# A change to a kernel

A Trainium2 kernel in Tile. Each change is traced through the code before it is run; then its result is given, and at the end why.

## The inputs

From the reference program:

~~~python
D_MODEL = 1024
BATCH = 1
SEQ = 256
DEPTH = 2
D_FF = 4 * D_MODEL
NORM_EPS = 1e-6
N_EVEN = (DEPTH + 1) // 2
N_ODD = DEPTH // 2
GDN_HEADS = 8
GDN_HEAD_DIM = 64
GDN_WIDTH = GDN_HEADS * GDN_HEAD_DIM
GDN_CONV = 4
GDN_CHUNK = 64
SC_WIDTH = D_MODEL - GDN_WIDTH
SC_CONV = 3
EVEN_IN = 4 * GDN_WIDTH + 2 * GDN_HEADS + 3 * SC_WIDTH
NSA_HEADS = 16
NSA_HEAD_DIM = D_MODEL // NSA_HEADS
NSA_KV_GROUPS = 4
NSA_HPG = NSA_HEADS // NSA_KV_GROUPS
NSA_KV_WIDTH = NSA_KV_GROUPS * NSA_HEAD_DIM
CMP_BLOCK = 32
CMP_STRIDE = 16
CMP_HIDDEN = 256
SEL_BLOCK = 64
N_SELECT = 16
WINDOW = 512
Q_BLOCK = 128
ODD_IN = NSA_HEADS * NSA_HEAD_DIM + 6 * NSA_KV_WIDTH + 3 * NSA_HEADS
ROPE_THETA = 500000.0
ROPE_DIM = NSA_HEAD_DIM // 4
kernel_name = 'hybrid_gdn_shortconv_nsa_trunk'
_drawn_inputs = setup_inputs
def setup_inputs(seed: int = 0) -> dict:
    key = jax.random.key(seed)
    ks = jax.random.split(key, 24)
    f32 = jnp.float32
    def nrm(k, shape, scale):
        return jax.random.normal(k, shape, f32) * scale
    def gain(k, shape):
        return 1.0 + 0.01 * jax.random.normal(k, shape, f32)
    dt = jnp.exp(jax.random.uniform(ks[9], (N_EVEN, GDN_HEADS), f32, math.log(1e-3), math.log(0.1)))
    return {
        'x': nrm(ks[0], (BATCH, SEQ, D_MODEL), 1.0),
        'mix_norm': gain(ks[1], (DEPTH, D_MODEL)),
        'mlp_norm': gain(ks[2], (DEPTH, D_MODEL)),
        'w_up': nrm(ks[3], (DEPTH, D_MODEL, D_FF), D_MODEL ** -0.5),
        'w_down': nrm(ks[4], (DEPTH, D_FF, D_MODEL), D_FF ** -0.5),
        'final_norm': gain(ks[5], (D_MODEL,)),
        'ev_w_in': nrm(ks[6], (N_EVEN, D_MODEL, EVEN_IN), D_MODEL ** -0.5),
        'ev_qkv_conv': nrm(ks[7], (N_EVEN, GDN_CONV, 3 * GDN_WIDTH), GDN_CONV ** -0.5),
        'ev_a_log': jnp.log(jax.random.uniform(ks[8], (N_EVEN, GDN_HEADS), f32, 1.0, 16.0)),
        'ev_dt_bias': dt + jnp.log(-jnp.expm1(-dt)),
        'ev_o_norm': gain(ks[10], (N_EVEN, GDN_HEAD_DIM)),
        'ev_sc_conv': nrm(ks[11], (N_EVEN, SC_CONV, SC_WIDTH), SC_CONV ** -0.5),
        'ev_w_out': nrm(ks[12], (N_EVEN, GDN_WIDTH + SC_WIDTH, D_MODEL), D_MODEL ** -0.5),
        'od_w_in': nrm(ks[13], (N_ODD, D_MODEL, ODD_IN), D_MODEL ** -0.5),
        'od_cmp_pos': nrm(ks[14], (N_ODD, CMP_BLOCK, NSA_HEAD_DIM), 0.1),
        'od_cmp_k_w1': nrm(ks[15], (N_ODD, CMP_BLOCK * NSA_HEAD_DIM, CMP_HIDDEN), (CMP_BLOCK * NSA_HEAD_DIM) ** -0.5),
        'od_cmp_k_w2': nrm(ks[16], (N_ODD, CMP_HIDDEN, NSA_HEAD_DIM), CMP_HIDDEN ** -0.5),
        'od_cmp_v_w1': nrm(ks[17], (N_ODD, CMP_BLOCK * NSA_HEAD_DIM, CMP_HIDDEN), (CMP_BLOCK * NSA_HEAD_DIM) ** -0.5),
        'od_cmp_v_w2': nrm(ks[18], (N_ODD, CMP_HIDDEN, NSA_HEAD_DIM), CMP_HIDDEN ** -0.5),
        'od_w_out': nrm(ks[19], (N_ODD, NSA_HEADS * NSA_HEAD_DIM, D_MODEL), D_MODEL ** -0.5),
    }
def setup_inputs(seed=0):
    import zlib
    import numpy as np
    out = dict(_drawn_inputs(seed))
    spreads = {}
    factors = {'mix_norm': 11.58,
     'mlp_norm': 155.218,
     'final_norm': 157.98,
     'ev_o_norm': 200.0,
     'od_cmp_pos': 200.0,
     'od_cmp_k_w1': 23.24,
     'od_cmp_k_w2': 23.472,
     'od_w_in': 7.627,
     'od_cmp_v_w1': 8.0,
     'od_cmp_v_w2': 8.0,
     'od_w_out': 7.572}
    for name, (base, spread) in spreads.items():
        noise = np.random.default_rng([zlib.crc32(name.encode()), seed]).standard_normal(out[name].shape)
        drawn = base * np.exp(spread * noise) if base else spread * noise
        out[name] = jnp.asarray(drawn.astype(out[name].dtype))
    for name, factor in factors.items():
        out[name] = (out[name] * factor).astype(out[name].dtype)
    return out
~~~

## The kernel

This version passes the check below. Parts that the changes do not touch are left out, as marked.

~~~python
from contextlib import ExitStack
import numpy as np
import concourse.bass as bass
import concourse.bacc as bacc
import concourse.tile as tile
from concourse import mybir
from concourse.bass_utils import run_bass_kernel_spmd
F32 = mybir.dt.float32
F32R = mybir.dt.float32r
BF16 = mybir.dt.bfloat16
I32 = mybir.dt.int32
AF = mybir.ActivationFunctionType
OP = mybir.AluOpType
AX = mybir.AxisListType
PSUM = bass.MemoryType.PSUM
D = 1024
T = 256
KT = D // 128
# ... lines 19 to 21 left out
CH = 4096
UN = 1024
# ... lines 24 to 26 left out
STORE, GST = (0, 2, 4, 6, 8), (2,)
# ... lines 28 to 34 left out
TICK, BUSY = 10240 / 3, 1500.0
MAIN, SPLIT, SHARE, LIMIT, FLOOR, CAP, SPARE = 9, 0.5, 0.5, 300, -1500.0, 4000.0, 1
ORDER1 = ('kk', 'q0', 'kc', 'vg', 'cmp', 'q1', 'wo')
def _fm(w, ko):
    a = w.reshape(KT, 128, 4, 128)
    a = a.transpose(1, 0, 2, 3) if ko else a.transpose(1, 2, 0, 3)
    return a.reshape(128, CH)
def _plan():
    w = UN, (1,) * 4
    l1 = []
    for k in ORDER1:
        l1 += {'vg': [(560, (1,) * 8)], 'cmp': [(0, (UN,) * 8)], 'wo': [w, w]}.get(k, [w])
    return [(UN // 2, FIRST), (528, (1,) * 8)] + [w] * 7 + [w] * 16 + l1 + [w] * 16
def _layout(i):
    ev = i['ev_w_in'][0]
    od = i['od_w_in'][0]
    chunks = []
    seg = lambda w, a, b: w[:, a:b]
    tok = lambda w: w.reshape(KT, 128, -1).transpose(1, 0, 2).reshape(128, -1)
    first = [_fm(seg(ev, 512, 1024), not TOK_FIRST)]
    first.append(tok(np.concatenate([seg(ev, 1536, 1792), seg(ev, 2048, 2056),
                                      seg(ev, 1792, 2048), seg(ev, 2056, 2064)], axis=1)))
    chunks.extend(first[::-1] if TOK_FIRST else first)
# ... lines 58 to 65 stand in the diff
            chunks.append(_fm(up[:, c * 512:(c + 1) * 512], c == 0))
        d4 = dn.reshape(32, 128, 8, 128).transpose(2, 1, 0, 3)
        for m in range(8):
            chunks.append(d4[m].reshape(128, CH))
    mlp(0)
    part = {'kc': [_fm(seg(od, 1024, 1536), ORDER1[0] == 'kc')]}
    ks, vs, kw, vw = [od[:, a:a + 256] for a in (1536, 1792, 2048, 2304)]
    kk = np.stack([ks.reshape(D, 2, 128), kw.reshape(D, 2, 128)], axis=2)
    part['kk'] = [_fm(kk.reshape(D, 512), ORDER1[0] == 'kk')]
    gl = od[:, 2560:].reshape(D, 4, 4, 3).transpose(0, 3, 2, 1).reshape(D, 48)
    vg = np.concatenate([vs, gl[:, :24], vw, gl[:, 24:]], axis=1)
    part['vg'] = [tok(vg)]
    part['cmp'] = [np.stack([i[n][0].reshape(16, 128, 256) for n in ('od_cmp_k_w1', 'od_cmp_v_w1')], axis=2)
                   .transpose(1, 0, 2, 3).reshape(128, 2 * CH)]
    q = od[:, :1024].reshape(D, 2, 2, 4, 64).transpose(0, 3, 1, 2, 4).reshape(D, 1024)
# ... lines 81 to 87 stand in the diff
    par = {}
    col = lambda v: v.reshape(-1, 128).T
    rep = lambda v: np.broadcast_to(v.reshape(1, -1), (128, v.size))
    par['wn'] = np.concatenate([col(v) for v in (i['mix_norm'][0], i['mlp_norm'][0], i['mix_norm'][1],
                                                 i['mlp_norm'][1], i['final_norm'])], axis=1)
    par['ident'] = np.eye(128)
    par['hsel'] = np.kron(np.eye(2), np.ones((64, 1)))
    par['taps'] = i['ev_qkv_conv'][0].reshape(4, 12, 128).transpose(2, 1, 0).reshape(128, 48)
# ... lines 96 to 101 left out
    par['lvl'] = np.concatenate([((b[:, None] // s) % 2 == 1) & (c[None, :] // s == b[:, None] // s - 1)
                                 for s in (1, 2, 4, 8, 16)], axis=1)
    par['i32'] = b[:, None] == c[None, :]
    par['onorm'] = rep(i['ev_o_norm'][0])
    par['sctap'] = i['ev_sc_conv'][0].reshape(3, 4, 128).transpose(2, 1, 0).reshape(128, 12)
# ... lines 107 to 109 left out
    one, zero = np.ones((48, T)), np.zeros((48, T))
# ... lines 111 to 117 left out
    for nm, k in (('w2k', 'od_cmp_k_w2'), ('w2v', 'od_cmp_v_w2')):
# ... lines 119 to 122 left out
    for k, v in par.items():
# ... lines 124 to 126 left out
        parts.append(v)
    xt = i['x'][0].reshape(T, KT, 128).transpose(2, 1, 0).reshape(128, KT * T)
    c32 = lambda a: np.ascontiguousarray(a, dtype=np.float32)
    flat = []
    for c, (n, split) in zip(chunks, _plan(), strict=True):
        for per in split:
            k = per * n or per
            flat.append(np.ravel(c[:, :k]))
            c = c[:, k:]
    return c32(np.concatenate(flat)), c32(xt), c32(np.concatenate(parts, axis=1)), off
class Order:
    OUT = {None: 0.0, 'PE': 175.0, 'V': 10.0, 'A': 10.0, 'G': 10.0, 'D': 1200.0}
    IN = {'PE': 43.0, 'V': 23.0, 'A': 23.0, 'G': 68.0, 'D': 60.0}
    OVER = {'PE': 0.0, 'V': 80.0, 'A': 95.0, 'G': 40.0, 'D': 0.0}
    def __init__(self, banks):
        self.free = {k: 1500.0 for k in self.IN}
# ... lines 143 to 149 stand in the diff
        c = self.cur
        if prio is None:
            prio = 1 if c is None or c.prio in (MAIN, SPLIT) else c.prio
        s = Stream(gen, prio, c)
        self.streams.append(s)
        self._next(s, None)
    def flag(self, name):
        self.flags.setdefault(name, self._now())
    def _now(self):
        c = self.cur
        return max(c.hold, c.t + self.OUT[c.last])
    def release(self, bank):
        self.banks.append((self._now(), self.held.pop(id(bank))[0]))
    def give(self, name):
        self.tokens[name].append(self._now())
    def _lag(self, s, eng):
        return 0.0 if eng == s.last else self.OUT[s.last] + self.IN[eng]
    def spend(self, eng, cost, cols=0.0, port=False):
        c = self.cur
        start = max(self.free[eng], c.hold + self.IN[eng], c.t + self._lag(c, eng))
        if eng == 'PE':
            tick = int(start / TICK)
            if self.cols.get(tick - 1, 0.0) < BUSY:
                cost *= 2
            self.cols[tick] = self.cols.get(tick, 0.0) + cols
            gap = min(start - self.free[eng], 3000.0)
            self.debt = min(max(FLOOR, self.debt + SHARE * 2.4 * (cost + gap) - cols), CAP)
        elif eng == 'G':
            start = max(start, self.port[2])
            self.port[:2] = start, start + cost
        elif port:
            if self.port[0] - cost < start < self.port[1]:
                start = self.port[1]
            self.port[2] = start + cost
# ... lines 184 to 189 stand in the diff
    def _next(self, s, value):
        prev, self.cur = self.cur, s
        try:
            s.want = s.gen.send(value)
        except StopIteration:
            self.streams.remove(s)
        self.cur = prev
    def _start(self, s):
        w = s.want
        if isinstance(w, str):
            return max(self.free[w], s.hold + self.IN[w], s.t + self._lag(s, w)), w
        if isinstance(w, dict):
            now = lambda e: max(self.free[e], s.hold + self.IN[e], s.t + self._lag(s, e))
            e = min(w, key=lambda e: now(e) + w[e])
            return now(e), e
        if w[0] == 'flag':
            at = self.flags.get(w[1])
        elif w[0] == 'bank':
            k = self.spare if s.prio == MAIN else 0
            at = sorted(self.banks)[k][0] if len(self.banks) > k else None
        else:
            at = min(self.tokens.setdefault(w[1], [0.0] * w[2]), default=None)
        return None if at is None else max(s.t, s.hold, at), at
    def run(self):
        while self.streams:
            best = None
            for i, s in enumerate(self.streams):
                t, at = self._start(s)
                prio = -1 if s.prio == MAIN and self.debt > self.limit else s.prio
                if t is not None:
                    key = t + (0.0 if isinstance(s.want, tuple) else YIELD[min(int(prio), 2)]), prio, i
                    if best is None or key < best[0]:
                        best = key, s, at
            assert best, [s.want for s in self.streams]
            _, s, at = best
            w, value = s.want, None
            if isinstance(w, (str, dict)):
                value = at
            else:
                s.hold = max(s.hold, at)
                if w[0] == 'bank':
                    slot = min(self.banks)
# ... lines 232 to 237 stand in the diff
class Stream:
    def __init__(self, gen, prio, parent):
        self.gen, self.prio, self.want = gen, prio, None
        self.t, self.last, self.hold = (parent.t, parent.last, parent.hold) if parent else (0.0, None, 0.0)
TABLES = {AF.Exp: ('e',), AF.Ln: ('l',), AF.Silu: ('s',), AF.Tanh: ('e', 's')}
class Timed:
    def __init__(self, order, name, eng):
        self.order, self.name, self.eng = order, name, eng
    def __getattr__(self, op):
        f = getattr(self.eng, op)
        def call(*a, **k):
            r = f(*a, **k)
            self.order.spend(self.name, *self.cost(op, a, k))
# ... lines 251 to 266 left out
    def other(self, op, a, k, aps, size):
# ... lines 268 to 288 left out
        need = TABLES.get(a[2] if op == 'activation' else None)
        swap = 0.0
        if need and self.order.table not in need:
            self.order.table, swap = need[0], 1283.0
        return (swap + (150 if aps[1].space == PSUM else 188) + 0.85 * n + 95 * isinstance(k.get('scale'), bass.AP)
                + 190 * ('accum_out' in k)),
# ... lines 295 to 301 stand in the diff
    with ExitStack() as ctx, tc.manual_schedule():
        _build(ctx, nc, tc, wts, xin, parin, out, off)
def view(bank, *shape):
    v = bank[:, :int(np.prod(shape))]
    names = "abcd"[:len(shape)]
    return v.rearrange("p (%s) -> p %s" % (" ".join(names), " ".join(names)), **dict(zip(names, shape)))
def _build(ctx, nc, tc, wts, xin, parin, out, off):
    e = Ctx()
    order = e.order = Order(8)
    V, A, PE, G = e.eng = [Timed(order, n, x) for n, x in (('V', nc.vector), ('A', nc.scalar), ('PE', nc.tensor),
                                                           ('G', nc.gpsimd))]
    e.nc, e.tc, e.off = nc, tc, off
    spawn, flag, release = order.spawn, order.flag, order.release
    pool = lambda name, bufs=1, **k: ctx.enter_context(tc.tile_pool(name=name, bufs=bufs, **k))
    const = pool("const")
    stage = pool("stage", SB)
    unitp = pool("unit")
    actp = pool("act", 1)
    tmp = e.tmp = pool("tmp", 2)
    psum = pool("ps", space=PSUM)
    order.get_bank = lambda i: psum.tile([128, 512], F32, name=f"b{i}")
    npar = off['rc'][0]
    par = const.tile([128, npar], F32, name="par")
# ... lines 325 to 335 stand in the diff
        b = yield BANK
        for _ in range(WARM):
            yield 'PE'
            PE.matmul(b, w[:, :128], w, start=True, stop=True)
        release(b)
    pieces, units, left, raw, place = [], [], [], [], []
    at = slot = 0
    for n, split in _plan():
        fits = 2 if 0 < n * max(split) <= UN // 2 else 1
        for j in range(len(split)):
            place.append((slot + j // fits, j % fits * (UN // 2)))
        slot = place[-1][0] + 1
        left += [0] * (slot - len(left))
        for per in split:
            if n:
                units += [(len(pieces), u * n, n) for u in range(per)]
            else:
                raw.append(len(pieces))
            left[place[len(pieces)][0]] += per
            pieces.append((at, per * n or per))
            at += 128 * pieces[-1][1]
    staged, made, taken = {}, {}, [0]
    def get(dst, src, k, name):
        yield 'D'
        nc.sync.dma_start(dst, src)
        order.spend('D', k * 512 / 330)
        flag(name)
# ... lines 363 to 366 left out
    def loads():
        cut = off['ident'][0]
        before = {P2: [get(par[:, cut:], parin[:, cut:npar], npar - cut, 'par2')],
                  RT: [get(e.rtab, parin[:, npar:].rearrange("p (a t) -> p a t", a=2), 2 * T, 'rtab')]}
# ... lines 371 to 373 left out
        before[HEAD] = head + before.get(HEAD, [])
        for p, (pos, k) in enumerate(pieces):
            for g in before.get(p, ()):
                yield from g
            slot, o = place[p]
# ... lines 379 to 385 left out
    def splits(first):
        for i in range(first, len(units), 2):
# ... lines 388 to 393 left out
            hi = unitp.tile([128, UN + 64], F32R, name=f"uh{i % UB}", tag=f"uh{i % UB}")[:, 32:32 + UN]
            lo = unitp.tile([128, UN + 64], F32R, name=f"ul{i % UB}")[:, :UN]
# ... lines 396 to 408 left out
        G.dma_start(lo.bitcast(F32), src, accum_op=OP.add)
        order.later(DLAT)
        split_done(i)
    def split_done(i):
        slot = place[units[i][0]][0]
# ... lines 414 to 417 left out
    def unit(keep=1):
        n = taken[0]
        taken[0] += 1
        if n >= keep:
            flag(f'ud{n - keep}')
        yield 'flag', f'u{n}'
        return made[n]
# ... lines 425 to 429 left out
    e.unit, e.unit_done = unit, lambda back: flag(f'ud{taken[0] - back}')
    P = e.P = lambda k: par[:, off[k][0]:off[k][0] + off[k][1]]
# ... lines 432 to 453 left out
    def mm256(acc, hi, lo, xh, xl, first, last):
        PE.matmul(acc, hi, xh, start=first, stop=False)
        PE.matmul(acc, hi, xl, start=False, stop=False)
        PE.matmul(acc, lo, xh, start=False, stop=last)
    e.mm512, e.mm256 = mm512, mm256
    def banks(n):
        r = []
        for _ in range(n):
            b = yield BANK
            r.append(b)
        return r
    e.banks = banks
    def proj_ko(norm, evac, wide=True, prio=None, per=2):
        accs = yield from banks(4)
        def piece(k, m, u):
            at = k % per * 512 + m * 128
            s = slice(at, at + 128)
            hi, lo = u
            if wide:
                mm512(accs[m], hi[:, s], lo[:, s], norm.x[:, k], k == 0, k == KT - 1)
            else:
                mm256(accs[m][:, :T], hi[:, s], lo[:, s], norm.x[:, k, 0], norm.x[:, k, 1], k == 0, k == KT - 1)
# ... lines 476 to 495 left out
    def proj_m(x, n, evac, wide=False):
        for m in range(n):
            hi, lo = yield from unit()
# ... lines 499 to 508 left out
    def proj_tok(norm, half, finish, prio=None):
        accs = yield from banks(4)
        for k in range(KT):
            hi, lo = yield from unit()
# ... lines 513 to 521 left out
    def proj_out(x, ready, nxt):
        accs = yield from banks(4)
        for k in range(KT - 2):
            yield from ready(k)
            hi, lo = yield from unit()
            for m in range(8):
                if m % GO == 0:
                    yield 'PE'
                s = slice(m * 128, m * 128 + 128)
                mm256(view(accs[m // 2], 2, T)[:, m % 2], hi[:, s], lo[:, s], *x(k), k == 0 and m % 2 == 0, False)
        us = []
        for k in (KT - 2, KT - 1):
            yield from ready(k)
            u = yield from unit(1 + len(us))
            us.append(u)
        def evac(m, acc):
            yield 'V'
            V.tensor_add(X[:, m - 1:m + 1], X[:, m - 1:m + 1], view(acc, 2, T))
            release(acc)
            spawn(nxt.ready(m - 1))
            spawn(nxt.ready(m))
        for m in range(8):
            for k in (KT - 2, KT - 1):
                yield 'PE'
                hi, lo = us[k - KT + 2]
                s = slice(m * 128, m * 128 + 128)
                mm256(view(accs[m // 2], 2, T)[:, m % 2], hi[:, s], lo[:, s], *x(k), False, k == KT - 1 and m % 2 == 1)
# ... lines 549 to 554 stand in the diff
        tb = tmp.tile([128, T], F32, name="tb", bufs=3)
        A.activation(tb, acc[:, T:], AF.Copy)
        yield 'V'
        V.tensor_add(dst, acc[:, :T], tb)
        release(acc)
    def hilo(hi, lo, src):
        yield 'A'
        A.activation(hi, src, AF.Copy)
        yield 'V'
        V.tensor_sub(lo, src, hi.bitcast(F32))
    def rsqrt(dst, v, n):
        t = tmp.tile([128, 16], F32, name="rqt", bufs=3)[:, :n]
        V.tensor_scalar(dst.bitcast(I32), v.bitcast(I32), -0.5, float(0x5f3759df), op0=OP.mult, op1=OP.add)
        V.tensor_mul(t, dst, dst)
        V.tensor_mul(t, t, v)
        V.scalar_tensor_tensor(t, t, -10 / 3, t, op0=OP.add, op1=OP.mult)
        V.scalar_tensor_tensor(dst, t, 5.0, dst, op0=OP.add, op1=OP.mult)
        V.tensor_mul(t, dst, dst)
        V.scalar_tensor_tensor(t, t, -27 / 1024, v, op0=OP.mult, op1=OP.mult)
        V.scalar_tensor_tensor(dst, t, 9 / 16, dst, op0=OP.add, op1=OP.mult)
    e.addab, e.hilo, e.rsqrt = addab, hilo, rsqrt
    class Norm:
        def __init__(self, idx, last=False):
# ... lines 578 to 581 left out
        def ready(self, m):
            w = self.w[:, m:m + 1]
            if self.acc is None:
                self.acc = tmp.tile([128, T], F32, name="nacc", bufs=1)
                if not self.last:
                    x = actp.tile([128, KT * 2 * T + 64], F32R, name="x")[:, 16:16 + KT * 2 * T]
                    self.x = x.rearrange("p (k a t) -> p k a t", k=KT, a=2)
            if not self.last:
                pick = yield dict(A=400, V=261 + (XBIAS if self.idx else XB0))
                if pick == 'A':
                    A.activation(self.x[:, m, 0], X[:, m], AF.Copy, scale=w)
                else:
                    V.tensor_scalar(self.x[:, m, 0], X[:, m], w, None, op0=OP.mult)
                yield 'V'
                V.scalar_tensor_tensor(self.x[:, m, 1], X[:, m], w, self.x[:, m, 0].bitcast(F32),
                                       op0=OP.mult, op1=OP.subtract)
                flag(f'n{self.idx}x{m}')
            self.begun += 1
            first = self.begun == 1
            if not first:
                yield 'take', 'sq', 3
            yield 'A'
            self.count += 1
            last = self.count == KT
            sq = self.acc if first else tmp.tile([128, T], F32, name="sq", bufs=3)
            A.activation(sq, X[:, m], AF.Square)
            if first:
                flag(f'n{self.idx}first')
            else:
                yield 'flag', f'n{self.idx}first'
                if last:
                    yield 'flag', f'n{self.idx}sum'
                    spawn(self.finish(sq), 0)
                else:
                    pick = yield dict(V=334) if not self.idx else dict(G=687)
                    (V if pick == 'V' else G).tensor_add(self.acc, self.acc, sq)
                    order.give('sq')
                    self.sums += 1
                    if self.sums == KT - 2:
                        flag(f'n{self.idx}sum')
            if self.last:
                yield 'G'
                G.tensor_mul(X[:, m], X[:, m], w.to_broadcast([128, T]))
                flag(f'xw{m}')
        def finish(self, sq):
            if not self.last:
                yield 'V'
                V.tensor_add(self.acc, self.acc, sq)
                order.give('sq')
            parts = [self.acc, sq] if self.last else [self.acc]
# ... lines 632 to 637 stand in the diff
                              stop=(t == 1 and x is parts[-1]))
            yield 'V'
            ms = tmp.tile([128, 2], F32, name="ms")
            V.tensor_scalar(ms, ss[:, :2], 1.0 / D, EPS, op0=OP.mult, op1=OP.add)
            release(ss)
            self.col = const.tile([128, 2], F32, name="ncol", bufs=2)
            rsqrt(self.col, ms, 2)
# ... lines 645 to 650 stand in the diff
                self.rows = rb[:, :T]
                flag('rows')
            yield 'A'
            self.rbc = const.tile([128, T], F32, name="rbc", bufs=2)
            A.activation(self.rbc, rb[:, :T], AF.Copy)
            if not self.last:
                release(rb)
            flag(f'norm{self.idx}')
    def main():
        n0 = Norm(0)
        def start(m):
            yield 'flag', f'x{m}'
            yield 'flag', 'par'
            yield from n0.ready(m)
        for m in range(KT):
# ... lines 666 to 670 left out
        order.limit, order.spare = 1e9, SPARE1
# ... lines 672 to 676 left out
        def store(i, a, b):
            for m in range(a, b):
                yield 'flag', f'xw{m}'
            eng = 'G' if i in GST else 'V'
# ... lines 681 to 683 left out
            (G if eng == 'G' else V).tensor_mul(X[:, a:b], X[:, a:b], rows[:, None, :].to_broadcast([128, b - a, T]))
# ... lines 685 to 693 left out
def mlp(e, n, nxt):
    tc, tmp, X, order = e.tc, e.tmp, e.X, e.order
    V, A, PE, G = e.eng
    with tc.tile_pool(name="up", bufs=1) as up:
        U = up.tile([128, 32, 2, T], F32R, name="U")
        def evac(base):
            def f(m, acc):
                yield 'take', 'mlp', 3
                yield 'A'
                t = tmp.tile([128, T], F32, name="t", bufs=3)
                A.activation(t, acc[:, :T], AF.Relu)
                order.release(acc)
                u = up.tile([128, T], F32, name="u", bufs=3)
                A.activation(u, t, AF.Square)
                A.activation(U[:, base + m, 0], u, AF.Copy)
                yield 'V'
                V.tensor_sub(U[:, base + m, 1], u, U[:, base + m, 0].bitcast(F32))
                order.flag(f'U{n.idx}.{base + m}')
                order.give('mlp')
            return f
        yield from e.proj_ko(n, evac(0), wide=False)
# ... lines 715 to 732 left out
        for m in range(KT):
            acc = yield BANK
            for k in range(32):
                if k % 8 == 0:
                    hi, lo = yield from e.unit()
# ... lines 738 to 743 left out
def layer0(e, n, nxt):
    nc, tc, tmp, X, P, ident, order = e.nc, e.tc, e.tmp, e.X, e.P, e.ident, e.order
    V, A, PE, G = e.eng
    rsqrt, hilo, banks = e.rsqrt, e.hilo, e.banks
    spawn, flag, release, give = order.spawn, order.flag, order.release, order.give
    with ExitStack() as ctx:
        p1 = ctx.enter_context(tc.tile_pool(name="g1", bufs=1))
        p2 = ctx.enter_context(tc.tile_pool(name="g2", bufs=2))
        m4 = ctx.enter_context(tc.tile_pool(name="m4", bufs=1))
# ... lines 753 to 873 left out
        def conv_evac(m0, dst, done, pool=(), twice=False):
            left = [4]
            def evac(m, acc):
                yield 'flag', 'norm0'
                kind = 'pool' if m in pool else 'conv'
                yield 'take', kind, 2
                yield 'V'
                pre = padded(kind)
                V.tensor_mul(pre[:, 4:], acc[:, :T], n.rbc)
                release(acc)
                yield 'take', 'cv' + kind, CVB[kind]
                c = p2.tile([128, T], F32, name="cv" + kind, bufs=CVB[kind])
                w = taps[:, m0 + m]
                if m in pool:
                    yield from pool_conv(c, pre, w, 4)
                else:
                    pick = yield TAP
                    if pick == 'A':
                        A.activation(c, pre[:, 4:], AF.Copy, scale=w[:, 3:4])
                    else:
                        V.tensor_scalar(c, pre[:, 4:], w[:, 3:4], None, op0=OP.mult)
                    for j in range(3):
                        yield 'V'
                        V.scalar_tensor_tensor(c, pre[:, 1 + j:1 + j + T], w[:, j:j + 1], c, op0=OP.mult, op1=OP.add)
                give(kind)
                if twice:
                    yield 'A'
                    A.activation(dst[:, m], c, AF.Tanh, scale=0.5)
                    yield 'V'
                    V.scalar_tensor_tensor(dst[:, m], dst[:, m], 1.0, c, op0=OP.add, op1=OP.mult)
                else:
                    yield 'flag', 'E1'
                    if GZ:
                        yield 'flag', 'eg'
                    yield 'A'
                    A.activation(dst[:, m], c, AF.Silu)
                give('cv' + kind)
                left[0] -= 1
                if not left[0]:
                    flag(done)
# ... lines 914 to 969 left out
        def invert(c):
# ... lines 971 to 984 left out
            def step(shift, mask=None):
                yb = yield BANK
# ... lines 987 to 1047 left out
        def solve(c, rhs):
            x = big(f"x{c}")
            lb, hb = yield from banks(2)
            lo, hi = view(lb, 8, 64), view(hb, 8, 64)
# ... lines 1052 to 1058 left out
            yb = yield BANK
# ... lines 1060 to 1129 left out
        ya = []
        def output(c):
# ... lines 1132 to 1161 left out
            ss = tmp.tile([128, 8], F32, name="oss")
# ... lines 1163 to 1172 left out
            if c == 0:
                p1.tile([128, 40], F32, name="gap1")
                ya.extend(p1.tile([128, 4, T], F32R, name=f"ya{a}", tag=("kb", "yl")[a]) for a in range(2))
# ... lines 1176 to 1180 left out
        yb = []
        sc = {}
        def cg_evac(m, acc):
            if m == 0:
# ... lines 1185 to 1187 left out
                sc['cg'] = p1.tile([128, 4, T], F32, name="CG", tag="vf")
                sc['r2'] = tmp.tile([128, T], F32, name="r2", bufs=1)
# ... lines 1190 to 1209 left out
        def bg_evac(m, acc):
# ... lines 1211 to 1213 left out
            if not yb:
                yb.extend(m4.tile([128, 4, T], F32R, name=f"yb{a}") for a in range(2))
# ... lines 1216 to 1219 left out
            yield from hilo(yb[0][:, m], yb[1][:, m], t)
            give('bg')
            flag(f'yb{m}')
# ... lines 1223 to 1237 left out
        yield from e.proj_m(n.x, 4, bg_evac)
        def ready(k):
            if k < 4:
                yield 'flag', f'yb{k}'
# ... lines 1242 to 1248 stand in the diff
    hilo, banks = e.hilo, e.banks
    spawn, flag, release, give = order.spawn, order.flag, order.release, order.give
    with ExitStack() as ctx:
        p1 = ctx.enter_context(tc.tile_pool(name="a1", bufs=1))
        p2 = ctx.enter_context(tc.tile_pool(name="a2", bufs=2))
        small = lambda nm, *sh: p1.tile([128, *sh], F32, name=nm)
        KC = p1.tile([128, 2, 4, 128], F32, name="kc", tag="px1_4")
        rtab, rope = e.rtab, small("rope", 2, T)
        rs8, hcol = small("rs8", 2), small("hcol", 2)
        swap = [(i + 8) % 16 if i < 16 else i for i in range(32)]
        KD = p1.tile([128, 2, 2, 2, T], F32R, name="KD")
        KL = p1.tile([128, 2, 2, T], F32R, name="KL")
        VT, gate = small("VT", 2, 2, 256), small("gate", 2, 48)
        gates = gate.rearrange("p t (b i g) -> p t b i g", b=3, i=4)
        KCB = small("KCB", 2, 2, 16)
        VCB = [small(f"VCB{p}", 128) for p in range(2)]
        VCB2 = [[p1.tile([128, 128], F32R, name=f"vcb{p}{a}") for a in range(2)] if CL else VCB[p] for p in range(2)]
        hv = small("hv", 2, 4, 32)
        ohl = [None] * 4
        pcs = [small(f"pc{b}", 2, 4, 32) for b in range(2)]
        cneg = P('cneg').rearrange("p (t n) -> p t n", t=2)
        valid = P('valid').rearrange("p (t n) -> p t n", t=2)
        def clear():
            yield 'G'
            for t in (*VCB, *pcs, KCB, hv):
                G.memset(t, 0.0)
            flag('cleared')
        def scales():
            yield 'flag', 'norm2'
            yield 'V'
            for t, f in ((rs8, 0.125), (hcol, 0.5)):
                V.tensor_scalar(t, n.col, f, None, op0=OP.mult)
            flag('scales')
            yield 'G'
# ... lines 1283 to 1285 left out
            V.tensor_scalar(rtab, rope, 0.125, None, op0=OP.mult)
            flag('ropeq')
        def copy(dst, src, eng):
            n = int(np.prod(src.shape[1:]))
            ps = src.space == PSUM
            pick = yield dict(A=(52 if ps else 95) + 0.83 * n, V=68 + (1.04 if ps else 0.52) * n) if PK else eng
# ... lines 1292 to 1308 left out
        p1.tile([128, 16], F32, name="gap1")
# ... lines 1310 to 1321 left out
        def ks_evac(m, acc):
# ... lines 1323 to 1336 left out
            own = [slice(64 * s, 64 * s + 64) for s in range(2)]
            for s in range(2):
                yield from copy(KD[own[s], s, m // 2, m % 2], t[own[s]], 'A')
            for s in range(2):
                yield from copy(KD[own[1 - s], s, m // 2, m % 2], t[own[s]], 'V')
            yield 'V'
            for s in range(2):
                V.tensor_sub(KL[own[s], m // 2, m % 2], t[own[s]], KD[own[s], s, m // 2, m % 2].bitcast(F32))
            give('ks')
            flag(f'ks{m}')
        def v_evac(accs):
            yield 'flag', 'scales'
            for t in range(2):
                for b in range(2):
                    yield 'A'
                    a = accs[2 * t + b]
# ... lines 1353 to 1356 left out
            V.tensor_scalar(gate, gate, 0.5, 0.5, op0=OP.mult, op1=OP.add)
            flag('VT')
        def compress():
            for i in range(2):
                yield 'flag', f'blocks{i}'
            hb = yield BANK
# ... lines 1363 to 1373 left out
        def compressed(hb):
# ... lines 1375 to 1381 left out
            tb = yield BANK
# ... lines 1383 to 1421 left out
        def attend(i, p, QQ, use):
            u = 2 * i + p
            yield 'take', f'slot{u % SLOTS}', 1
# ... lines 1425 to 1431 left out
            (V if pick == 'V' else G).tensor_mul(r, QQ[:, p], rtab[:, 0])
# ... lines 1433 to 1437 left out
            yield 'take', 'qr', 3
            qr = p2.tile([128, 2, T], F32R, name="qr", bufs=3)
            own = [slice(64 * s, 64 * s + 64) for s in range(2)]
            for s in range(2):
                yield from copy(qr[own[s], s], r[own[s]], 'A')
            yield 'V'
            for s in range(2):
                V.tensor_sub(qr[own[1 - s], s], r[own[s]], qr[own[s], s].bitcast(F32))
            give('rope')
            nm, den = (p2.tile([128, 2, 2, 2], F32, name=k, bufs=SLOTS) for k in ("nm", "den"))
            PX = [p1.tile([128, 2, 2, 128 * (t + 1)], F32, name=f"px{t}_{u % SLOTS}") for t in range(2)]
            for b in range(2):
# ... lines 1450 to 1469 stand in the diff
        def soften(u, s, t, bank, sc, PX, nm, den):
            yield 'V'
            V.tensor_reduce(nm[:, t, s], sc, axis=AX.X, op=OP.max, negate=True)
            for b in range(2):
                yield 'A'
                A.activation(PX[t][:, s, b], sc[:, b], AF.Exp, bias=nm[:, t, s, b:b + 1],
# ... lines 1476 to 1481 stand in the diff
                for s in range(2):
                    yield 'flag', f'px{u}.{s}{t}'
            yield 'flag', 'VT'
            yield 'V'
            V.reciprocal(den, den)
            V.tensor_mul(den, den, gates[:, :, 1:3, i, 2 * p:2 * p + 2].rearrange("p t b g -> p t g b"))
            for b in range(2):
                for s in range(2):
                    for t in range(2):
                        x, w, n = PX[t][:, s, b], den[:, t, s, b:b + 1], 128 * (t + 1)
                        pick = yield dict(V=128 + 0.52 * n, A=145 + 0.83 * n, G=160 + 2.09 * n) if PW else 'V' if t else 'G'
                        if pick == 'V':
                            V.tensor_scalar(x, x, w, None, op0=OP.mult)
# ... lines 1495 to 1500 left out
        def compare(i, QQ, use):
# ... lines 1502 to 1535 left out
            pt = view(pb, 2, 128)
# ... lines 1537 to 1550 left out
        def combine(i, p, PX):
            u = 2 * i + p
            yield 'flag', f'pw{u}.0'
            ob = yield BANK
            O = ob[:, :T]
            turns, spreads = [4], [2]
            for b in range(2):
                yield 'flag', f'pw{u}.{b}'
                tss = [None, None]
                for s in range(2):
                    spawn(turn(u, b, s, PX, tss, turns))
                spawn(spread(i, p, b, tss, O, spreads))
            yield 'flag', f'pv{u}'
            yield 'flag', 'cmp1'
            yield 'flag', f'pct{i}'
            yield 'PE'
            pct, left = pcts[i]
            if CL:
                x = pct.rearrange("p a t q -> p a (t q)")
                e.mm256(O, *VCB2[p], x[:, 0], x[:, 1], False, True)
# ... lines 1571 to 1575 left out
            if ohl[i] is None:
                ohl[i] = p1.tile([128, 2, 2, T], F32R, name=f"ohl{i}", tag=f"ohl{i}")
            yield from hilo(ohl[i][:, 0, p], ohl[i][:, 1, p], O)
            release(ob)
            flag(f'o{u}')
        def turn(u, b, s, PX, tss, left):
            tb = yield BANK
# ... lines 1583 to 1588 stand in the diff
            left[0] -= 1
            if not left[0]:
                give(f'slot{u % SLOTS}')
            ts = p2.tile([128, 384], F32, name="pts", tag="pts", bufs=PTS)
            yield from copy(ts, tp, 'V' if s else 'A')
            release(tb)
            tss[s] = ts
            flag(f'ts{u}.{b}{s}')
        def spread(i, p, b, tss, O, left):
# ... lines 1598 to 1600 left out
            for s in range(2):
                g = 2 * p + s
                PE.matmul(O[64 * s:64 * s + 64], VT[:, 0, b, g * 64:g * 64 + 64], tss[s][:, :256],
                          start=left[0] == 2, stop=False)
            for s in range(2):
                g = 2 * p + s
                PE.matmul(O[64 * s:64 * s + 64, 128:], VT[:, 1, b, g * 64:g * 64 + 64], tss[s][:, 256:],
# ... lines 1608 to 1612 left out
        cur = {}
        def q_evac(base):
            def f(m, acc):
                i, p = divmod(base + m, 2)
                if p == 0:
                    yield 'take', 'QQ', 3
                    cur[i] = p2.tile([128, 2, T], F32, name="QQ", bufs=3), [3], [2]
                    flag(f'QQ{i}')
                yield 'flag', f'QQ{i}'
                QQ, uses, left = cur[i]
                def use():
                    uses[0] -= 1
                    if not uses[0]:
                        give('QQ')
                yield from copy(QQ[:, p], acc[:, :T], 'V' if p else 'A')
                release(acc)
                spawn(attend(i, p, QQ, use), 1 + 0.1 * (2 * i + p))
                left[0] -= 1
                if not left[0]:
                    spawn(compare(i, QQ, use), 1 + 0.2 * i)
# ... lines 1633 to 1635 left out
        for k in ORDER1:
            if k in ('kc', 'kk'):
                evac, wide = (kc_evac, False) if k == 'kc' else (ks_evac, False)
                if k == ORDER1[0]:
                    yield from e.proj_ko(n, evac, wide=wide)
                else:
                    yield from e.proj_m(n.x, 4, evac, wide=wide)
            elif k == 'vg':
                yield from e.proj_tok(n, 280, v_evac)
            elif k == 'cmp':
                yield from compress()
            elif k in ('q0', 'q1'):
# ... lines 1648 to 1654 stand in the diff
    nc = bacc.Bacc("TRN2", target_bir_lowering=False, num_devices=1)
    arrays, aps = {}, []
    for name, a in (("wts", wts), ("xt", xt), ("par", par)):
        arrays[name] = a
        aps.append(nc.dram_tensor(name, a.shape, mybir.dt.from_np(a.dtype), kind="ExternalInput").ap())
    out = nc.dram_tensor("out_0_dram", (128, KT, T), F32, kind="ExternalOutput").ap()
# ... lines 1661 to 1664 left out
    return np.ascontiguousarray(o.transpose(2, 1, 0).reshape(1, T, D))
~~~

## The check

Each version is built for the chip and then run in the instruction-level simulator with its race detector on. The run must end, and the outputs must be finite and agree with the reference within bounds. A version can fail by a data race, a semaphore race, a deadlock, NaN or inf, wrong values, a read of memory that it has not written, or a refusal by the build. The simulator fills memory that was never written with NaN and refuses most reads of bytes that still belong to an earlier tile. Tile gives a tile its slot at its first write; tiles of one tag take their slots in the order in which the code first writes them, while other ready work may be reordered; a deadlock over slots is found when the kernel is built.

## Change 1, to the kernel above

~~~diff
--- before.py
+++ after.py
@@ -58,8 +58,11 @@
     for c in (1024, 0, 2576, 3088, 2064):
         chunks.append(_fm(seg(ev, c, c + 512), False))
     eo = i['ev_w_out'][0].reshape(2, 4, 128, 1024)
-    for h in (1, 0):
-        chunks.append(eo[h].transpose(1, 0, 2).reshape(128, CH))
+    if HALF[0]:
+        a = eo[::-1].reshape(8, 128, 2, 512).transpose(2, 1, 0, 3)
+        chunks.extend(a.reshape(2, 128, CH))
+    else:
+        chunks.extend(eo[h].transpose(1, 0, 2).reshape(128, CH) for h in (1, 0))
     def mlp(l):
         up, dn = i['w_up'][l], i['w_down'][l]
         for c in range(8):
@@ -81,7 +84,8 @@
     for c in range(2):
         part[f'q{c}'] = [_fm(q[:, c * 512:(c + 1) * 512], False)]
     wo = i['od_w_out'][0].reshape(2, 2, 4, 64, 1024).transpose(2, 0, 1, 3, 4).reshape(1024, 1024)
-    part['wo'] = [h.transpose(1, 0, 2).reshape(128, CH) for h in wo.reshape(2, 4, 128, 1024)]
+    part['wo'] = [h.transpose(1, 0, 2).reshape(128, CH) for h in
+                  (wo.reshape(8, 128, 2, 512).transpose(2, 0, 1, 3) if HALF[1] else wo.reshape(2, 4, 128, 1024))]
     for k in ORDER1:
         chunks.extend(part[k])
     mlp(1)
@@ -143,7 +147,7 @@
         self.port = [0.0, 0.0, 0.0]
         self.streams, self.cur, self.flags = [], None, {}
         self.banks = [(0.0, i) for i in range(banks)]
-        self.get_bank, self.held, self.spare = None, {}, SPARE
+        self.get_bank, self.held, self.since, self.spare = None, {}, {}, SPARE
         self.tokens, self.table = {}, 'e'
         self.cols, self.debt, self.limit = {}, 0.0, LIMIT
     def spawn(self, gen, prio=None):
@@ -184,6 +188,10 @@
         c.t = start + cost
         self.free[eng] = c.t - self.OVER[eng]
         c.last = eng
+    def idle(self, eng, bank):
+        c = self.cur
+        start = max(c.hold + self.IN[eng], c.t + self._lag(c, eng))
+        return start - max(self.free[eng], self.since[id(bank)] + self.IN[eng])
     def later(self, ns):
         self.cur.t += ns
         self.cur.last = None
@@ -232,6 +240,7 @@
                     self.banks.remove(slot)
                     value = self.get_bank(slot[1])
                     self.held[id(value)] = slot[1], value
+                    self.since[id(value)] = slot[0]
                 elif w[0] == 'take':
                     self.tokens[w[1]].remove(min(self.tokens[w[1]]))
             self._next(s, value)
@@ -295,7 +304,8 @@
 BANK = ('bank',)
 UB, SB, SPARE1 = 4, 8, 0
 SLOTS, PTS = 4, 4
-WARM = 9
+WARM, KEEP, KMAX = 11, 900.0, 8
+ONE, WO, HALF = 1, 0, (0, 0)
 class Ctx:
     pass
 def build(nc, tc, wts, xin, parin, out, off):
@@ -325,11 +335,21 @@
     X = e.X = const.tile([128, KT, T], F32, name="X")
     e.rtab = const.tile([128, 2, T], F32, name="rtab")
     ones = const.tile([128, 1], F32, name="ones")
+    e.zeros = const.tile([128, 512], BF16, name="zeros")
+    def keep(bank):
+        gap = order.idle('PE', bank)
+        if gap > KEEP:
+            n = min(int((gap - 400) / 215), KMAX)
+            for _ in range(n):
+                nc.tensor.matmul(bank, e.zeros[:, :128], e.zeros, start=True, stop=True)
+            at = int(order.free['PE'] / TICK)
+            order.cols[at] = order.cols.get(at, 0.0) + n * 512
+    e.keep = keep
     def begin():
         yield 'V'
         V.memset(ones, 1.0)
         tmp.tile([128, 72], F32, name="gap", bufs=1)
-        w = unitp.tile([128, 2 * UN + 128], BF16, name="warm", tag=f"uh{UB - 1}")[:, :512]
+        w = e.zeros
         V.memset(w, 0.0)
         yield 'A'
         A.activation(tmp.tile([128, 1], F32, name="tb", bufs=3), ones, AF.Copy)
@@ -549,6 +569,37 @@
             if m % 2:
                 spawn(evac(m, accs[m // 2]))
         e.unit_done(2)
+    def proj_half(x, ready, nxt):
+        def evac(m, acc):
+            yield 'V'
+            V.tensor_add(X[:, m - 1:m + 1], X[:, m - 1:m + 1], view(acc, 2, T))
+            release(acc)
+            spawn(nxt.ready(m - 1))
+            spawn(nxt.ready(m))
+        for half in range(2):
+            accs = yield from banks(2)
+            def piece(k, m, u):
+                at = k % 2 * 512 + m * 128
+                hi, lo = (a[:, at:at + 128] for a in u)
+                mm256(view(accs[m // 2], 2, T)[:, m % 2], hi, lo, *x(k), k == 0 and m % 2 == 0, k == KT - 1 and m % 2 == 1)
+            for k in range(KT - 2):
+                yield from ready(k)
+                if k % 2 == 0:
+                    u = yield from unit()
+                for m in range(4):
+                    yield 'PE'
+                    piece(k, m, u)
+            for k in (KT - 2, KT - 1):
+                yield from ready(k)
+            u = yield from unit()
+            for m in range(4):
+                for k in (KT - 2, KT - 1):
+                    yield 'PE'
+                    piece(k, m, u)
+                if m % 2:
+                    spawn(evac(4 * half + m, accs[m // 2]))
+        e.unit_done(1)
+    e.proj_half = proj_half
     e.proj_ko, e.proj_m, e.proj_tok, e.proj_out = proj_ko, proj_m, proj_tok, proj_out
     def addab(acc, dst):
         yield 'A'
@@ -632,6 +683,8 @@
             yield 'flag', 'par2'
             ss = yield BANK
             yield 'PE'
+            if self.last:
+                keep(ss)
             for i, x in enumerate(parts):
                 for t in range(2):
                     PE.matmul(ss[:, t:t + 1], x[:, t * 128:t * 128 + 128], ones, start=(t == 0 and i == 0),
@@ -645,6 +698,8 @@
             flag(f'col{self.idx}')
             rb = yield BANK
             yield 'PE'
+            if self.last:
+                keep(rb)
             for t in range(2):
                 PE.transpose(rb[:, t * 128:t * 128 + 128], self.col[:, t:t + 1].to_broadcast([128, 128]), ident)
             if self.last:
@@ -1242,7 +1297,7 @@
             else:
                 yield 'flag', 'ya0'
                 yield 'flag', 'ya1'
-        yield from e.proj_out(lambda k: [y[:, k % 4] for y in (yb if k < 4 else ya)], ready, nxt)
+        yield from (e.proj_half if HALF[0] else e.proj_out)(lambda k: [y[:, k % 4] for y in (yb if k < 4 else ya)], ready, nxt)
 def layer1(e, n, nxt):
     nc, tc, tmp, X, P, ident, order = e.nc, e.tc, e.tmp, e.X, e.P, e.ident, e.order
     V, A, PE, G = e.eng
@@ -1450,20 +1505,30 @@
                 yield 'flag', f'ks{2 * p + b}'
             for t in range(2):
                 n = 128 * (t + 1)
-                bk = yield from banks(2)
-                sc = [view(b, 2, n) for b in bk]
+                one = ONE and not t
+                if one:
+                    b = yield BANK
+                    bk, sc = [b, b], [view(b, 2, 2, n)[:, s] for s in range(2)]
+                else:
+                    bk = yield from banks(2)
+                    sc = [view(b, 2, n) for b in bk]
                 q = slice(t * 128, t * 128 + 128)
                 yield 'PE'
-                for s in range(2):
-                    PE.matmul(sc[s], qr[:, s, q], KD[:, s, p, :, :n], start=True, stop=False)
-                yield 'PE'
-                for s in range(2):
-                    PE.matmul(sc[s], qr[own[s], s, q], KL[own[s], p, :, :n], start=False, stop=False)
+                e.keep(bk[0])
+                high = lambda s: PE.matmul(sc[s], qr[:, s, q], KD[:, s, p, :, :n], start=not (one and s), stop=False)
+                low = lambda s: PE.matmul(sc[s], qr[own[s], s, q], KL[own[s], p, :, :n], start=False, stop=False)
+                for f, s in ((high, 0), (low, 0), (high, 1), (low, 1)) if one else ((high, 0), (high, 1), (low, 0), (low, 1)):
+                    f(s)
+                    if f is high and s and not one:
+                        yield 'PE'
                 yield 'PE'
                 for s in range(2):
                     PE.matmul(sc[s][:, :, n - 128:], e.identb, e.ngeb[:, None, :].to_broadcast([128, 2, 128]),
-                              start=False, stop=True)
-                    spawn(soften(u, s, t, bk[s], sc[s], PX, nm, den))
+                              start=False, stop=not one or s == 1)
+                    if not one:
+                        spawn(soften(u, s, t, bk[s], sc[s], PX, nm, den))
+                if one:
+                    spawn(soften2(u, bk[0], PX, nm, den))
             give('qr')
             spawn(weigh(i, p, PX, den))
             spawn(combine(i, p, PX))
@@ -1476,6 +1541,17 @@
                              accum_out=den[:, t, s, b:b + 1])
             release(bank)
             flag(f'px{u}.{s}{t}')
+        def soften2(u, bank, PX, nm, den):
+            sc = view(bank, 2, 2, 128)
+            yield 'V'
+            V.tensor_reduce(nm[:, 0], sc, axis=AX.X, op=OP.max, negate=True)
+            for s in range(2):
+                for b in range(2):
+                    yield 'A'
+                    A.activation(PX[0][:, s, b], sc[:, s, b], AF.Exp, bias=nm[:, 0, s, b:b + 1],
+                                 accum_out=den[:, 0, s, b:b + 1])
+                flag(f'px{u}.{s}0')
+            release(bank)
         def weigh(i, p, PX, den):
             u = 2 * i + p
             for t in range(2):
@@ -1583,6 +1659,7 @@
             tp = tb[:, :384]
             yield 'take', 'pts', PTS
             yield 'PE'
+            e.keep(tb)
             PE.transpose(tp[:, :128], PX[0][:, s, b], ident)
             PE.transpose(tp[:, 128:256], PX[1][:, s, b, :128], ident)
             PE.transpose(tp[:, 256:], PX[1][:, s, b, 128:], ident)
@@ -1648,7 +1725,8 @@
                 yield from e.proj_m(n.x, 4, q_evac(4 * int(k[1])))
         def ready(k):
             yield 'flag', f'o{k}'
-        yield from e.proj_out(lambda k: [ohl[k // 2][:, a, k % 2] for a in range(2)], ready, nxt)
+        yield 'flag', f'o{WO}'
+        yield from (e.proj_half if HALF[1] else e.proj_out)(lambda k: [ohl[k // 2][:, a, k % 2] for a in range(2)], ready, nxt)
 def kernel(**inputs):
     i = {k: np.asarray(v) for k, v in inputs.items()}
     wts, xt, par, off = _layout(i)
~~~

### Trace

1. The diff, hunk by hunk.
- `_layout`, `eo` and `part['wo']`: new `HALF` branches; `HALF = (0, 0)`.
- `Order`: new dict `since`, new method `idle`, and `since[id(value)] = slot[0]` when a bank is taken. Host side only.
- Constants: `WARM` 9 to 11, `KEEP = 900.0`, `KMAX = 8`, `ONE = 1`, `WO = 0`.
- `e.zeros`: const tile [128, 512] BF16. `keep(bank)` issues up to 8 zero matmuls over a whole PSUM bank.
- `begin`: the warm tile leaves tag `uh3` and becomes `e.zeros`.
- `proj_half`: a new function.
- `finish`: `keep(ss)` and `keep(rb)` for the last norm.
- `layer0` end: `proj_half` or `proj_out`.
- `attend`: for t = 0, one bank holds both s, with new flags and order; `e.keep(bk[0])`; `soften2`.
- `turn`: `e.keep(tb)`.
- `layer1` end: waits for flag `o0`.

2. Layout. With `HALF[0] = 0` the else branch extends with h = 1, 0 and the same expression as before. With `HALF[1] = 0`, `wo.reshape(2, 4, 128, 1024)` is iterated as before. `HALF` is a module name read at call time. `proj_half` is defined and never called. The weights are unchanged.

3. `idle`. It reads `self.since[id(bank)]`. Every call passes the object that `yield BANK` returned (`ss`, `rb`, `tb`, `bk[0]`), not a view, and `since` is filled before `_next(s, value)`. No missing key. With gap > 900, n = int(500/215) = 2 or more, capped at 8.

4. `e.zeros`. Who writes it first? `w = e.zeros; V.memset(w, 0.0)` in `begin`, traced at the start, long before layer 1. The warm matmul reads the same tile. It adds 1 KiB per partition to `const`; the total cannot be formed, since SB is 8 but the stage tile and parts of most pools are left out. The old warm tile was 2176 × 2 = 4352 bytes, and `hi` is 1088 × 4 = 4352 bytes, so tag `uh3` keeps its size. The removed tile takes one wait with it: unit 3 no longer waits for the warm matmuls, and it no longer shares their bytes.

5. `keep`. `nc.tensor.matmul(bank, e.zeros[:, :128], e.zeros, start=True, stop=True)` has K = 128, M = 128, N = 512 and fp32 output, so exactly one bank. It is called after `yield 'PE'` and before the stream's real matmuls into the bank just taken. It leaves zeros and all written-bits set. Can a later matmul add to stale data?
- `ss`: the first matmul has `start=(t == 0 and i == 0)`, which clears the bank's bits; column 1 then overwrites.
- `rb`, `tb`: fp32 transposes follow. If a transpose overwrites, the result is right; if it added, it would add to zero.
- `bk[0]`: `high(0)` has `start=True`.
The data is correct in each case. Earlier readers of the bank belong to an earlier tile of name `b{i}`, whose release orders the new first write.

6. `attend`, t = 1 (`one` false). The order is high0, high1, yield, low0, low1, yield, then the masks, with `start=True` for both and `stop=True`. This matches the old code apart from `keep`.

7. `attend`, t = 0, n = 128. `view(b, 2, 2, 128)` covers 512 columns; `sc[0]` is columns 0–255 and `sc[1]` columns 256–511. The PE sequence:
- high0: `start = not (True and 0)` = True; clears all four quadrants of the bank and writes 0–255.
- low0: adds onto 0–255.
- high1: `start = not (True and 1)` = False; bits of 256–511 are clear, so it overwrites.
- low1: adds onto 256–511.
- masks: `sc[s][:, :, 0:]` covers each half and adds; `stop` only at s = 1.
This is the idiom the Trainium skill's "PSUM — Partial Sum Buffer" gives for two groups in one bank: the start flag on the first matmul only, with disjoint columns. The arithmetic is right.

8. Row tiles in the shared bank. `low(s)` reads `qr[own[s], s, q]` and `KL[own[s], ...]`, so low0 has K = 64 from partition 0 and low1 has K = 64 from partition 64. These are different row tiles. Before, they wrote `bk[0]` and `bk[1]`; now both write bank `b`, all four quadrants. The same PSUM page warns that two TensorE writes from different row tiles of one tiling mode into one bank and quadrant collide, and that software must synchronise them. Does anything order low0 and low1?
- No semaphore lies between them: Tile gives two TensorE instructions queue order only, and names this case as the one it does not make safe.
- Between them stands high1, a full 128-row matmul of 256 columns. The Trainium skill's "TensorE: Matmul & The Clock Gate" states that matmuls start and end in program order and that a weight load overlaps running matmuls on other row groups or in the background buffer. high1 streams through the rows low0 uses, and low1 through rows high1 uses, so the array rows plausibly separate the two.
- The Trainium skill does not say that an interposed full-array matmul counts as the required synchronisation.
The interleaving (high0, low0, high1, low1) keeps the two row tiles from being neighbours; whether that is accepted as an order is examined next.

9. Can low0's writes still be landing when low1 starts? low1 ends after high1, which ends after low0. high1 needs rows 0–63, occupied by low0 for its 256 streaming cycles, and low1 needs rows 64–127, occupied by high1 for 256 cycles. Between low0's last input and low1's first input lie about 256 cycles, against a drain of about 128 plus fixed latency. On the array the writes do not coincide. A check that goes by completion edges alone would find none, yet no printed line makes low0 and low1 adjacent. The suspicion shrinks to a possible conflict report, not a certain one.

10. `soften2`. `nm` is [128, 2, 2, 2], indexed [t, s, b]. The reduce of `sc` [128, 2, 2, 128] over X gives [128, 2, 2] into `nm[:, 0]`, order (s, b), as the bias `nm[:, 0, s, b:b + 1]` expects. It reads the whole bank after both masks are traced, since the spawn follows the loop. The activations depend on `nm`, so ScalarE reads after VectorE. All four `den[:, 0, s, b]` are written. Flags `px{u}.00` and `px{u}.10` match `px{u}.{s}{t}` in `weigh`. The bank is released once, after the last activation, matching one take.

11. `yield 'flag', 'o0'`. By `ORDER1`, q0 and q1 are projected before, and their evacuations spawn `attend(0, 0)` and `combine`, which sets `o0`. The main stream holds no bank during this wait, as `proj_out` takes its four afterwards. Bank pressure falls, and t = 0 takes one bank instead of two. No cycle is added.

12. `WARM = 11`: two more zero matmuls into the same bank, then `release(b)`.

13. Weighing. No fault is certain. The layout is unchanged, the zero matmuls precede a clearing start or leave zeros, and the shared-bank flags are right. The riskiest new access is low1 writing the bank low0 wrote from another row tile; it is closed by the order `(high, 0), (low, 0), (high, 1), (low, 1)`, which puts a full-array matmul between them, with a bank-conflict report left as a real possibility. Behind it rank the 1 KiB of added SBUF and a changed schedule over left-out lines. The forecast is a pass.

Verdict before the run: it passes the check (chance of passing: 62 in 100).

### Result

The version failed with a data race.

~~~text
PsumBankConflict: PSUM bank conflict (core 0): PE WRITE(b2_5513) and the earlier PE WRITE(b2_5513) both use PSUM bank 2, partitions 0-31, and nothing orders them: the earlier instruction is PE instruction #3530 and engine PE is only synchronized with PE instructions through #3504. PSUM collision: two Tensor Engine matmuls from different row tiles (stationary operands at SBUF partitions 0 and 64, tiling mode 64x128) write the same PSUM bank quadrant (partitions 0-127 and 0-127) without ordering. The PE array runs different row tiles of one tiling mode concurrently; on trn2 this is NRT error 1004 (PSUM_COLLISION) at 4 or more fp32 columns per matmul and silently wrong sums at 1-2 columns.
Prior Instruction I-5515 :  PE Matmult out=[dt.float32@b2_5513_set:[[512, 128], [1, 256]]] in=[dt.float32r@KL_4968_set:[[1024, 64], [256, 2], [1, 128]], dt.float32r@qr_5345_set:[[512, 64], [1, 128]]] start_tensor_calc=False stop_tensor_calc=False tile_size=(64, 128) tile_position=(0, 0) 
Current Instruction I-5517 :  PE Matmult out=[dt.float32@b2_5513_set+256:[[512, 128], [1, 256]]] in=[dt.float32r@KL_4968_set+65536:[[1024, 64], [256, 2], [1, 128]], dt.float32r@qr_5345_set+33024:[[512, 64], [1, 128]]] start_tensor_calc=False stop_tensor_calc=False tile_size=(64, 128) tile_position=(64, 0) 
~~~

## Trying a fix

Step 8 already found this fault and step 9 dismissed it. I-5515 is `low(0)` at tile position (0, 0), and I-5517 is `low(1)` at (64, 0), 256 columns further in `b2_5513`. High1 between them supplies no completion wait. A repair must supply one; a VectorE read between the halves does, without added SBUF.

~~~diff
--- before.py
+++ after.py
@@ -1516,18 +1516,26 @@
                 yield 'PE'
                 e.keep(bk[0])
-                high = lambda s: PE.matmul(sc[s], qr[:, s, q], KD[:, s, p, :, :n], start=not (one and s), stop=False)
+                high = lambda s: PE.matmul(sc[s], qr[:, s, q], KD[:, s, p, :, :n], start=True, stop=False)
                 low = lambda s: PE.matmul(sc[s], qr[own[s], s, q], KL[own[s], p, :, :n], start=False, stop=False)
-                for f, s in ((high, 0), (low, 0), (high, 1), (low, 1)) if one else ((high, 0), (high, 1), (low, 0), (low, 1)):
-                    f(s)
-                    if f is high and s and not one:
-                        yield 'PE'
-                yield 'PE'
-                for s in range(2):
-                    PE.matmul(sc[s][:, :, n - 128:], e.identb, e.ngeb[:, None, :].to_broadcast([128, 2, 128]),
-                              start=False, stop=not one or s == 1)
-                    if not one:
+                mask = lambda s: PE.matmul(sc[s][:, :, n - 128:], e.identb, e.ngeb[:, None, :].to_broadcast([128, 2, 128]),
+                                           start=False, stop=True)
+                if one:
+                    for s in range(2):
+                        for f in (high, low, mask):
+                            f(s)
+                        if s == 0:
+                            yield 'V'
+                            V.tensor_reduce(nm[:, 0, 0], sc[0], axis=AX.X, op=OP.max, negate=True)
+                            yield 'PE'
+                    spawn(soften2(u, bk[0], PX, nm, den))
+                else:
+                    for f, s in ((high, 0), (high, 1), (low, 0), (low, 1)):
+                        f(s)
+                        if f is high and s:
+                            yield 'PE'
+                    yield 'PE'
+                    for s in range(2):
+                        mask(s)
                         spawn(soften(u, s, t, bk[s], sc[s], PX, nm, den))
-                if one:
-                    spawn(soften2(u, bk[0], PX, nm, den))
             give('qr')
             spawn(weigh(i, p, PX, den))
@@ -1545,5 +1553,5 @@
             sc = view(bank, 2, 2, 128)
             yield 'V'
-            V.tensor_reduce(nm[:, 0], sc, axis=AX.X, op=OP.max, negate=True)
+            V.tensor_reduce(nm[:, 0, 1], sc[:, 1], axis=AX.X, op=OP.max, negate=True)
             for s in range(2):
                 for b in range(2):
~~~

The reduce of `sc[0]` waits for mask 0, and `high(1)` waits for that read of its bank, so low0 has completed before low1 starts. The first half is complete when `high(1)` clears the written-bits; its data stays. No tile or bank is added. The remaining risks are an ordering tracker that misses disjoint columns, the changed schedule over left-out lines, and a second hidden fault in the new `keep` calls. A pass is likelier than not. Chance of passing: 77 in 100.

The patched version passed the check.

The pass confirms that a VectorE read between the halves gives PE the wait it lacked; the patched version was not run on a chip. The patch cures the fault and keeps one bank for t = 0. It gives up the single reduce of `soften2`, and `high(1)` waits as well as `low(1)`. The sentence above that a repair must supply a wait was too strict: separate banks for the two low matmuls, as before the change, also avoid the collision. Setting `start=True` on `high(1)` and `stop=True` on the first mask was not tested alone, so neither is proven necessary.

## Why change 1 failed

The Trainium skill's "PSUM — Partial Sum Buffer" states the deciding rule: TensorE writes from different row tiles of one tiling mode into one bank and quadrant collide unless software synchronises them. Before the change, the two 64-row matmuls wrote `bk[0]` and `bk[1]`, separate banks, so they needed no order. The same page says that such a collision raises an error or silently gives wrong sums on a chip. Whether high1 keeps this pair apart there was not run.

The trace in hindsight. Step 8 named the right pair and the right rule, and noted "No semaphore lies between them". Step 9 then went wrong: "no printed line makes low0 and low1 adjacent. The suspicion shrinks to a possible conflict report". It assumed that only neighbouring row-tile matmuls conflict. The rule cited asks for synchronisation, not distance.

The timing in step 9, "occupied by low0 for its 256 streaming cycles", was an assumption, and so was the claim that high1 must wait for those rows. Step 9's flat "On the array the writes do not coincide" was therefore unsupported.

In the failing version no `yield` stands between low0 and low1, so each `attend` call at t = 0 issues the unordered pair on any schedule. Step 13's "No fault is certain" and "closed by the order" were false; the forecast should have been a failure by a data race. The runs showed no second fault. The start flags of step 7 were not what failed, though the patched version uses others: it completes the first half before `high(1)` clears the bits.

To carry over. When a change merges two matmul outputs into one PSUM bank, check the start partition and row count of every writer's stationary operand. Two partial-row matmuls of one tiling mode from different row tiles that would write the same quadrant of one bank need, for example, separate banks, a real wait or an explicit drain between them, or padding to 128 rows; another matmul issued between them did not count as ordering in this check.
